# A change to a kernel

A Trainium2 kernel in Tile. Each change is traced through the code before it is run; then its result is given, and at the end why.

## The inputs

From the reference program:

~~~python
D_MODEL = 1024
BATCH = 1
SEQ = 256
DEPTH = 2
D_MIX = D_MODEL
HEAD_DIM = 64
DIFF_HEADS = D_MIX // 256
DIFF_QK_DIM = HEAD_DIM
DIFF_V_DIM = 2 * HEAD_DIM
DSA_HEADS = D_MIX // 256
DSA_DIM = HEAD_DIM
IDX_HEADS = D_MIX // 128
IDX_DIM = HEAD_DIM
FOX_HEADS = D_MIX // 256
FOX_DIM = HEAD_DIM
DIFF_WIDTH = DIFF_HEADS * DIFF_V_DIM
DSA_WIDTH = DSA_HEADS * DSA_DIM
FOX_WIDTH = FOX_HEADS * FOX_DIM
DSA_TOPK_MAX = 256
Q_BLOCK = 128
ROPE_THETA = 10000.0
LN_EPS = 1e-5
SUBLN_EPS = 1e-5
NEG_INF = -1e30
DEEPNORM_ALPHA = (2 * DEPTH) ** 0.25
DEEPNORM_BETA = (8 * DEPTH) ** -0.25
IDX_WEIGHT_SCALE = (IDX_HEADS * IDX_DIM) ** -0.5
VALUE_COLS = ('diff_v', 'dsa_v', 'fox_v')
IN_WIDTH = sum(n for _, n in IN_SPLITS)
CTX_LEN = 256
GRID_W = 64
EPS = 1e-6
D_CONV = 512
CONV_WIDTH = 31
GLA_HEADS = 4
GLA_DK = 64
GLA_DV = 128
GLA_QK = GLA_HEADS * GLA_DK
GLA_V = GLA_HEADS * GLA_DV
GLA_RANK = 16
GLA_GATE_NORM = 16.0
GLA_CHUNK = 64
ATT_HEADS = 8
ATT_KV_HEADS = 2
ATT_HD = 64
def setup_inputs(seed=0):
    out = dict(first_inputs(seed))
    for name, value in second_inputs(seed + 1).items():
        if name != "x":
            out[name + "_2"] = value
    return out
def setup_inputs(seed=0):
    import zlib
    import numpy as np
    out = dict(_drawn_inputs(seed))
    spreads = {}
    factors = {'b_f': 64.0,
     'lam_q1': 4.398,
     'lam_k1': 4.757,
     'lam_q2': 5.287,
     'g_subln': 8.0,
     'norm_g_2': 8.0,
     'b_mod_2': 6.679,
     'b_in_2': 8.0,
     'conv_dw_b_2': 8.0,
     'conv_ln_g_2': 8.0,
     'conv_ln_b_2': 8.0,
     'gla_b_gate_2': 8.0,
     'gla_norm_g_2': 8.0,
     'q_norm_g_2': 8.0,
     'k_norm_g_2': 8.0}
    for name, (base, spread) in spreads.items():
        noise = np.random.default_rng([zlib.crc32(name.encode()), seed]).standard_normal(out[name].shape)
        drawn = base * np.exp(spread * noise) if base else spread * noise
        out[name] = jnp.asarray(drawn.astype(out[name].dtype))
    for name, factor in factors.items():
        out[name] = (out[name] * factor).astype(out[name].dtype)
    return out
~~~

## The kernel

This version passes the check below. Parts that the changes do not touch are left out, as marked.

~~~python
import math
from contextlib import ExitStack
import numpy as np
import concourse.bass as bass
import concourse.tile as tile
from concourse import mybir
from concourse._compat import with_exitstack
F32 = mybir.dt.float32
F32R = mybir.dt.float32r
BF = mybir.dt.bfloat16
I32 = mybir.dt.int32
AF = mybir.ActivationFunctionType
# ... lines 13 to 58 left out
def bc(ap, shape):
    return ap.to_broadcast(shape)
# ... lines 61 to 127 left out
def split_out(g, hi, lo, src, scale=1.0, scalar_ap=None):
    nc = g.nc
    sc = scalar_ap if scalar_ap is not None else scale
    nc.scalar.activation(hi, src, AF.Copy if scalar_ap is None else AF.Identity, scale=sc)
    return nc.vector.scalar_tensor_tensor(lo, src, sc, hi.bitcast(F32), op0=OP.mult, op1=OP.subtract)
def softmax_rows(g, ps, nh, K, scale, name):
# ... lines 134 to 137 left out
    nc.vector.tensor_scalar(nb, mx, -scale, None, op0=OP.mult)
    return nb
def block1(g, l, xTh, xTl, xtok, W, last, extra=lambda c: None, pre_out=lambda: None, hold=None, each=lambda tb: None):
    nc, sp, pp = g.nc, g.sp, g.pp
    li = 0.8 - 0.6 * math.exp(-0.3 * l)
    P = lambda n: g.par(f'{n}{l}')
    idf, idb, msk = g.idf, g.idb, g.causal
    tbs = [slice(0, 128), slice(128, 256)]
    def gemm(key, n, post, nch=4, seq=False, fill=None):
        ps = [pp.tile([128, 512], F32, name=f'g{l}{key}{tb}', tag='gm', bufs=g.GM) for tb in range(2)]
        def part(tb, js):
            for j in js:
                wh, wl = W.get(f'{l}{key}{j}')
                nk = wh.shape[1]
                for kk in range(nk):
                    k = nk * j + kk
# ... lines 154 to 163 left out
    def rope(ps, c0, nh, dst, tb, name):
        src = ps[:, c0:c0 + 64 * nh].rearrange("p (h d) -> p h d", d=64)
        cos, sin = g.rope1[:, tb, 0, :], g.rope1[:, tb, 1, :]
        t = g.t2([128, 8, 64], name + 'rt')
        nc.vector.tensor_mul(t[:, :nh, 0:32], src[:, :, 32:64], sin[:, None, 0:32].to_broadcast([128, nh, 32]))
        nc.vector.tensor_mul(t[:, :nh, 32:64], src[:, :, 0:32], sin[:, None, 32:64].to_broadcast([128, nh, 32]))
        nc.vector.tensor_mul(dst, src, cos[:, None, :].to_broadcast([128, nh, 64]))
        nc.vector.tensor_add(dst, dst, t[:, :nh])
    def transp(src, n, dst, name, eng):
        ps = pp.tile([128, 4, 128], F32, name=name + 'tp', tag='at', bufs=g.AT)
        for i in range(n):
            nc.tensor.transpose(ps[:, i, :], src[:, i * 128:(i + 1) * 128], idf)
# ... lines 176 to 186 left out
    av = fvn[:, 768:896].rearrange("p (a b) -> p a b", a=2)
    selw = [fvn[:, 896 + 128 * i:1024 + 128 * i].bitcast(BF) for i in range(2)]
    ff = sp.tile([128, 2, 4], F32, name=f'ff{l}', tag='ff', bufs=1)
    def post_a(ps, tb):
        ra = g.t2([128, 8, 64], f'ra{l}{tb}')
        rope(ps, 0, 6, ra[:, 0:6], tb, f'a{l}{tb}')
        r2 = g.t2([128, 4, 64], f'rb{l}{tb}')
        nc.vector.tensor_copy(r2.rearrange("p (a b) d -> p a b d", a=2),
                              ra[:, 4:6, None, :].to_broadcast([128, 2, 2, 64]))
        nc.scalar.copy(av[:, tb, :], ps[:, 384:448])
        nc.vector.tensor_scalar(aw[:, tb, :], ps[:, 448:456], float(512 ** -0.5), None, op0=OP.mult)
        nc.vector.tensor_copy(ff[:, tb, :], ps[:, 456:460])
        pt = pp.tile([128, 4, 128], F32, name=f'at{l}{tb}', tag='at', bufs=g.AT)
        for i in range(2):
            nc.tensor.transpose(pt[:, i, :], ra[:, 2 * i:2 * i + 2, :].rearrange("p a d -> p (a d)"), idf)
        for i in range(2):
            nc.tensor.transpose(pt[:, 2 + i, :], r2[:, 2 * i:2 * i + 2, :].rearrange("p a d -> p (a d)"), idf)
        nc.scalar.copy(aT[:, :, tbs[tb]], pt)
    def post_rope(ps, tb, dst, nm):
        r = g.t2([128, 8, 64], f'{nm}{l}{tb}')
        rope(ps, 0, 8, r, tb, f'{nm}{l}{tb}')
        transp(r.rearrange("p h d -> p (h d)"), 4, dst[:, :, tbs[tb]], f'{nm}{l}{tb}', 'a')
    def idx_scores(tb):
        K = 128 * (tb + 1)
        acc = g.t2([128, 2, 256], f'ia{l}{tb}')
# ... lines 212 to 214 left out
        for hs in [range(p + o, p + o + 2 * hpb, 2) for o in range(0, 8, 2 * hpb) for p in range(2)]:
            ps = pp.tile([128, hpb, K], F32, name=f'is{l}{tb}{hs[0]}', tag='at', bufs=g.AT)
# ... lines 217 to 219 left out
            rl = g.t2([128, hpb, K], f'ir{l}{tb}{hs[0]}')
# ... lines 221 to 233 left out
        wk = g.t2([128, 2, 256], f'wk{l}{tb}')
# ... lines 235 to 245 left out
    def attend(tb, nh, score, v_of, width, name, out):
        K = 128 * (tb + 1)
        nk = tb + 1
        sums = sp.tile([128, nh], F32, name=name + 'su', tag='su', bufs=4)
        po = pp.tile([128, nh, width], F32, name=name + 'po', tag='at', bufs=g.AT)
        for hs in (range(0, nh, 2), range(1, nh, 2)):
            n, h0 = len(hs), hs[0]
            ps = pp.tile([128, n, K], F32, name=f'{name}s{h0}', tag='at', bufs=g.AT)
# ... lines 254 to 257 left out
            for j, h in enumerate(hs):
                nc.scalar.activation(e[:, j, :], ps[:, j, :], AF.Exp, bias=nb[:, j:j + 1], scale=0.125,
                                     accum_out=sums[:, h:h + 1])
            pT = pp.tile([128, n, nk, 128], F32, name=f'{name}t{h0}', tag='at', bufs=g.AT)
            for j in range(n):
                for b in range(nk):
                    nc.tensor.transpose(pT[:, j, b, :], e[:, j, tbs[b]], idf)
            eT = g.tq([128, n, nk, 128], f'{name}T{h0}')
            nc.scalar.copy(eT, pT)
            for j, h in enumerate(hs):
                for b in range(nk):
                    nc.tensor.matmul(po[:, h, :], eT[:, j, b, :], v_of(h, b), start=b == 0, stop=b == nk - 1)
        out(po, sums)
    def mask_causal(ps):
        nc.tensor.matmul(ps, idb, msk, start=False, stop=True)
    def dsa(tb, sel):
# ... lines 274 to 277 left out
        def out(po, sums):
            rc = sp.tile([128, 4], F32, name=f'drc{l}{tb}', tag='rc', bufs=4)
            nc.vector.reciprocal(rc, sums)
            nc.vector.tensor_mul(mixed[:, tb, 512:768].rearrange("p (h d) -> p h d", d=64), po,
                                 rc[:, :, None].to_broadcast([128, 4, 64]))
        attend(tb, 4, score, lambda h, b: av[:, b, :], 64, f'da{l}{tb}', out)
# ... lines 284 to 288 left out
    def scalars():
        lam = P('lam')
        ls = sp.tile([128, 2], F32, name=f'ls{l}', tag='ls', bufs=1)
        scr = g.t2([128, 64], f'lscr{l}')
# ... lines 293 to 303 left out
    def diff(tb, nlam):
        K, nk = 128 * (tb + 1), tb + 1
        po = pp.tile([128, 4, 128], F32, name=f'dfo{l}{tb}', tag='at', bufs=g.AT)
# ... lines 307 to 309 left out
        for h0 in range(0, 4, hpg):
            es, nbs = [], []
            for m in range(2):
                r = slice(64 * m, 64 * m + 64)
                ps = pp.tile([128, hpg, K], F32, name=f'df{l}{tb}{h0}{m}', tag='at', bufs=g.AT)
                for j in range(hpg):
                    for b in range(nk):
# ... lines 317 to 321 left out
                for j in range(hpg):
                    nc.scalar.activation(e[:, j, :], ps[:, j, :], AF.Exp, bias=nb[:, j:j + 1], scale=0.125,
# ... lines 324 to 326 left out
            nc.vector.reciprocal(rcs[:, hsl, :], sums[:, hsl, :])
            pT = pp.tile([128, hpg, nk, 128], F32, name=f'dft{l}{tb}{h0}', tag='at', bufs=g.AT)
            for j in range(hpg):
# ... lines 330 to 333 left out
                for b in range(nk):
                    nc.tensor.transpose(pT[:, j, b, :], es[0][:, j, tbs[b]], idf)
            eT = g.tq([128, hpg, nk, 128], f'dfT{l}{tb}{h0}')
            nc.scalar.copy(eT, pT)
            for j in range(hpg):
                h = h0 + j
                for b in range(nk):
                    nc.tensor.matmul(po[:, h, :], eT[:, j, b, :], dv[:, b, 128 * h:128 * h + 128], start=b == 0,
                                     stop=b == nk - 1)
        ss = sp.tile([128, 4], F32, name=f'dss{l}{tb}', tag='dss', bufs=2)
        sq = g.t2([128, 128], f'dsq{l}{tb}')
        for h in range(4):
            nc.scalar.activation(sq, po[:, h, :], AF.Square, scale=rcs[:, h, 0:1], accum_out=ss[:, h:h + 1])
# ... lines 347 to 349 left out
        nc.vector.tensor_mul(mixed[:, tb, 0:512].rearrange("p (h d) -> p h d", d=128), po,
                             f[:, :, None].to_broadcast([128, 4, 128]))
    def fox_gates():
        z = sp.tile([128, 8], F32, name=f'fz{l}', tag='fz', bufs=1)
        zf = z.rearrange("p (t h) -> p t h", t=2)
        nc.vector.tensor_add(zf, ff, P('bf')[:, None, :].to_broadcast([128, 2, 4]))
# ... lines 356 to 361 left out
        nc.vector.reciprocal(s, s)
# ... lines 363 to 371 left out
        ps = pp.tile([4, 256], F32, name=f'fc{l}', tag='at', bufs=g.AT)
# ... lines 373 to 376 left out
    def fox(tb):
# ... lines 378 to 383 left out
        def out(po, sums):
            rc = sp.tile([128, 4], F32, name=f'frc{l}{tb}', tag='rc', bufs=4)
            nc.vector.reciprocal(rc, sums)
            nc.vector.tensor_mul(mixed[:, tb, 768:1024].rearrange("p (h d) -> p h d", d=64), po,
                                 rc[:, :, None].to_broadcast([128, 4, 64]))
# ... lines 389 to 400 left out
    def silu(c, ps, tb):
        tg = g.t2([128, 512], f'tg{l}{c}{tb}')
        nc.scalar.activation(tg, ps, AF.Tanh, scale=0.5)
        nc.vector.scalar_tensor_tensor(gates[:, tb, 512 * c:512 * c + 512], tg, 1.0, ps, op0=OP.add, op1=OP.mult)
    def gate(c, tb):
        sg = gates[:, tb, 512 * c:512 * c + 512]
        nc.vector.tensor_mul(sg, sg, mixed[:, tb, 512 * c:512 * c + 512])
        pt = pp.tile([128, 4, 128], F32, name=f'mt{l}{c}{tb}', tag='at', bufs=g.AT)
        for i in range(4):
            nc.tensor.transpose(pt[:, i, :], sg[:, 128 * i:128 * i + 128], idf)
        split_out(g, mTh[:, 4 * c:4 * c + 4, tbs[tb]], mTl[:, 4 * c:4 * c + 4, tbs[tb]], pt, 0.5, sc['g'] if c == 0 else None)
# ... lines 412 to 454 left out
    def norm(tb):
        y = mixed[:, tb, :]
        nm = sp.tile([128, 1], F32, name=f'nm{l}{tb}', tag='nm', bufs=2)
        nc.vector.tensor_scalar(nm, s2[tb][:, 0:1], s2[tb][:, 1:2], -1.0 / 1024, op0=OP.add, op1=OP.mult)
        sq = g.t2([128, 1024], f'lsq{l}{tb}', BF)
# ... lines 460 to 462 left out
        for c in range(2):
            cs = slice(512 * c, 512 * c + 512)
            nc.vector.tensor_scalar(y[:, cs], y[:, cs], nm, r, op0=OP.add, op1=OP.mult)
            pt = pp.tile([128, 4, 128], F32, name=f'yt{l}{tb}{c}', tag='at', bufs=g.AT)
            for i in range(4):
                nc.tensor.transpose(pt[:, i, :], y[:, 512 * c + 128 * i:512 * c + 128 * i + 128], idf)
            ks = slice(4 * c, 4 * c + 4)
            if last:
                for i in range(4):
                    k = 4 * c + i
                    nc.scalar.activation(nxT[:, k, tbs[tb]], pt[:, i, :], AF.Identity, scale=lg[:, k:k + 1],
                                         bias=lb[:, k:k + 1])
            else:
                x32 = g.t2([128, 4, 128], f'x32{l}{tb}{c}')
                for i in range(4):
                    k = 4 * c + i
                    nc.vector.tensor_scalar(x32[:, i, :], pt[:, i, :], lg[:, k:k + 1], lb[:, k:k + 1],
# ... lines 480 to 511 left out
for _n, _w in (('val', 512), ('glu', 512), ('cg', 512), ('gq', 256), ('gk', 256), ('gv', 512), ('gg', 512), ('lf', 16),
               ('lb', 16), ('aq', 512), ('ak', 128), ('av', 128), ('ag', 512), ('m1', 1024), ('m2', 1024), ('m3', 1024)):
# ... lines 514 to 523 left out
def units_in2():
# ... lines 525 to 530 left out
    akv = [O2['ak'], (O2['lf'][0], 32), O2['av']]
# ... lines 532 to 555 left out
def mod_unit(g, l, W, c, whole=False):
    nc, sp, pp = g.nc, g.sp, g.pp
# ... lines 558 to 573 left out
    pt = pp.tile([128, 4, 2], F32, name=f'modt{l}{c}', tag='at', bufs=g.AT)
    for i in range(4):
        nc.tensor.matmul(pt[:, i, :], r[:, 128 * i:128 * i + 128], g.idf[0:2, 0:2] if whole else g.sel4, start=True, stop=True)
    nc.vector.tensor_add(g.mod[l][:, 4 * c:4 * c + 4, :], pt,
                         g.bmod[l][:, 4 * c:4 * c + 4, None].to_broadcast([128, 4, 2]))
    if c in (2, 3):
        k = slice(4 * (c - 2), 4 * (c - 2) + 4)
        nc.vector.scalar_tensor_tensor(g.modA[l][:, k], g.mod[l][:, 4 * c:4 * c + 4, :], 1.0,
                                       g.ng[l][:, k, None].to_broadcast([128, 4, 2]), op0=OP.add, op1=OP.mult)
def norm_prep(g, l, seqs, hT, a, n):
    nc, sp, pp = g.nc, g.sp, g.pp
    nm = f'np{l}{seqs[0][1]}{a}'
    nb, ns = n // 128, len(seqs)
    ss = pp.tile([128, ns * nb], F32, name=nm + 'ss', tag='at', bufs=g.AT)
    nk = 512 // n
    for j, (sT, w) in enumerate(seqs):
        pr = g.t2([128, 2, 256], f'{nm}pr{j}')
        for i in range(8 // nk):
            q = g.t2([128, nk, n], f'{nm}q{j}{i}')
            nc.scalar.activation(q, sT[:, nk * i:nk * i + nk, a:a + n], AF.Square)
            p = pr[:, i % 2, 0:n]
            if i < 2:
                nc.vector.tensor_add(p, q[:, 0], q[:, 1])
            else:
                nc.vector.tensor_add(q[:, 0], q[:, 0], q[:, 1])
                nc.vector.tensor_add(p, p, q[:, 0])
            if nk == 4:
                nc.vector.tensor_add(q[:, 2], q[:, 2], q[:, 3])
                nc.vector.tensor_add(p, p, q[:, 2])
        for b in range(nb):
            c = nb * j + b
            for i in range(2):
                nc.tensor.matmul(ss[:, c:c + 1], pr[:, i, 128 * b:128 * b + 128], g.ones[:, 0:1], start=i == 0, stop=i == 1)
    y = rsqrt(g, ss, ns * nb, 1.0 / 1024, 1e-6, nm)
    rb = pp.tile([128, ns * n], F32, name=nm + 'rb', tag='at', bufs=g.AT)
    for c in range(ns * nb):
        nc.tensor.matmul(rb[:, 128 * c:128 * c + 128], y[:, c:c + 1].to_broadcast([128, 128]), g.idf, start=True, stop=True)
    for j, (sT, w) in enumerate(seqs):
        ts = slice(256 * w + a, 256 * w + a + n)
        for k in range(0, 8, nk):
            x = g.t2([128, nk, n], f'{nm}x{j}{k}')
            for i in range(nk):
                sh = g.mod[l][:, k + i, w:w + 1]
                hh, hl = (t[(k + i) // 4][:, (k + i) % 4, ts] for t in hT)
                nc.vector.scalar_tensor_tensor(x[:, i], sT[:, k + i, a:a + n], g.modA[l][:, k + i, w:w + 1],
                                               rb[:, n * j:n * j + n], op0=OP.mult, op1=OP.mult)
                nc.scalar.activation(hh, x[:, i], AF.Identity, bias=sh)
                nc.vector.scalar_tensor_tensor(hl, x[:, i], sh, hh.bitcast(F32), op0=OP.add, op1=OP.subtract)
def new_hT(g, l):
    return [[g.k8([128, 4, 512], f'hT{s}{i}_{l}', F32R) for i in range(2)] for s in 'hl']
def block2(g, l, hT, res_of, W, out=None, fill=lambda i: None):
    nc, sp, pp = g.nc, g.sp, g.pp
    full = l == 0
    T0, NT = (0, 512) if full else (256, 256)
    TB = range(4) if full else range(2, 4)
    tks = slice(T0, 512)
    idf = g.idf
    b_all, hb = g.bin[l], g.hbin[l]
    blk = lambda n, i: slice(BLK[n] + i, BLK[n] + i + 1)
    t2 = lambda nm, w=512, dt=F32: g.t2([128, w], f'{nm}_{l}', dt)
    k8 = lambda nm, sh, dt=F32: g.k8(sh, f'{nm}_{l}', dt)
    tgt = lambda nm: sp.tile([128, NT], F32, name=f'{nm}_{l}', tag='tg', bufs=TG)
    hTh, hTl = hT
    def fm(key, ts=tks):
        wh, wl = W.get(f'{l}{key}')
        n = ts.stop - ts.start
        ps = pp.tile([128, 512], F32, name=f'f{l}{key}', tag='gm', bufs=g.GM)
        for k in range(8):
            mm3(nc, ps[:, :n], wh[:, k], wl[:, k], hTh[k // 4][:, k % 4, ts], hTl[k // 4][:, k % 4, ts], k == 0, k == 7)
        return ps[:, :n]
    def tm(key, nch, tbs, n, post, seq=False):
        ps = {tb: pp.tile([128, 512], F32, name=f't{l}{key}{tb}', tag='gm', bufs=g.GM) for tb in tbs}
        def part(tb, js):
            c = slice(128 * tb, 128 * tb + 128)
            for j in js:
                wh, wl = W.get(f'{l}{key}{j}')
                for kk in range(wh.shape[1]):
                    k = (3 if nch == 3 else 2) * j + kk
                    mm3(nc, ps[tb][:, :n], hTh[k // 4][:, k % 4, c], hTl[k // 4][:, k % 4, c], wh[:, kk], wl[:, kk],
                        k == 0, k == 7)
        h = 0 if seq else nch // 2
        for j in range(h):
            for tb in tbs:
                part(tb, [j])
        for tb in tbs:
            part(tb, range(h, nch))
            post(ps[tb][:, :n], tb)
    def row(nm, n, parts=128):
        t = sp.tile([parts, n], F32, name=f'{nm}_{l}', tag='row', bufs=g.ROW)
        g.after(nc.sync.dma_start(t, g.rowsrc[nm](l)), W.last)
# ... lines 664 to 671 stand in the diff
    nc.gpsimd.memset(lrT[32:33, :], 1.0)
    qtok = k8('qtok', [128, NT // 128, 512])
    rs = sp.tile([128, 4, 8], F32, name=f'rs{l}', tag='rs', bufs=1)
    def qk_sq(src, nh, ss, nm):
        sq = t2(nm + 'sq', 64 * nh)
        nc.scalar.activation(sq, src, AF.Square)
        nc.vector.tensor_reduce(ss, sq.rearrange("p (h d) -> p h d", d=64), axis=AX.X, op=OP.add)
    def rope2(x, nh, tb, which, nm):
        cos, sin = g.rope2[l][:, which, 0, tb], g.rope2[l][:, which, 1, tb]
        t = t2(nm + 'rt', 64 * nh)
        v5 = lambda a: a.rearrange("p (h a f d) -> p h a f d", a=2, f=2, d=16)
        s4 = sin.rearrange("p (a f d) -> p a f d", a=2, f=2)
        for f in range(2):
            nc.vector.tensor_mul(v5(t)[:, :, :, f, :], v5(x)[:, :, :, 1 - f, :],
                                 s4[:, None, :, f, :].to_broadcast([128, nh, 2, 16]))
        x3 = x.rearrange("p (h d) -> p h d", d=64)
        nc.vector.tensor_mul(x3, x3, cos[:, None, :].to_broadcast([128, nh, 64]))
        nc.vector.tensor_add(x, x, t)
    def gain(x, nh, which):
        x3 = x.rearrange("p (h d) -> p h d", d=64)
        nc.vector.tensor_mul(x3, x3, g.qkg[l][:, which, None, :].to_broadcast([128, nh, 64]))
    kss = sp.tile([128, 8], F32, name=f'kss{l}', tag='kss', bufs=1)
    kbs = []
    def post_k(ps, tb):
        kl = t2(f'kb{tb}', 160)
        nc.vector.tensor_add(kl, ps[:, 0:160], akvb[:, 0:160])
        nc.vector.tensor_add(av2[:, tb, :, 0:64], ps[:, 160:288].rearrange("p (a d) -> p a d", a=2),
                             akvb[:, 160:288].rearrange("p (a d) -> p a d", a=2))
        kb = kl[:, 0:128]
        pt = pp.tile([32, 128], F32, name=f'lrt{l}{tb}', tag='at', bufs=g.AT)
        nc.tensor.transpose(pt, kl[:, 128:160], idf)
        nc.scalar.copy(lrT[0:32, 128 * tb:128 * tb + 128], pt)
        qk_sq(kb, 2, kss[:, 2 * tb:2 * tb + 2], f'k{tb}')
        ksl = kss[:, 2 * tb:2 * tb + 2]
        ky = rsqrt(g, ksl, 2, 1.0 / 64, 1e-6, f'kn{l}{tb}')
        k3 = kb.rearrange("p (h d) -> p h d", d=64)
        nc.vector.tensor_mul(k3, k3, ky[:, :, None].to_broadcast([128, 2, 64]))
        if tb < 2:
            gain(kb, 2, 1)
        else:
            rope2(kb, 2, tb - 2, 1, f'k{tb}')
        kd = t2(f'kd{tb}', 256)
        nc.vector.tensor_copy(kd.rearrange("p (a b d) -> p a b d", a=2, b=2), k3[:, :, None, :].to_broadcast([128, 2, 2, 64]))
        pt = pp.tile([128, 2, 128], F32, name=f'akt{l}{tb}', tag='at', bufs=g.AT)
        for i in range(2):
            nc.tensor.transpose(pt[:, i, :], kd[:, 128 * i:128 * i + 128], idf)
        ts = slice(128 * tb, 128 * tb + 128)
        nc.scalar.copy(k12[:, 0, :, ts], pt)
        nc.scalar.copy(k12[0:64, 1, :, ts], pt[0:64])
        nc.vector.tensor_sub(k12[64:128, 0, :, ts], pt[64:128], k12[64:128, 0, :, ts].bitcast(F32))
    def post_q(ps, tb):
        qb = t2(f'qb{tb}')
        nc.vector.tensor_add(qb, ps, aqb)
        qsl = rs[:, tb, :]
        qk_sq(qb, 8, qsl, f'q{tb}')
        y = rsqrt(g, qsl, 8, 1.0 / 64, 1e-6, f'qn{l}{tb}')
        nc.vector.tensor_scalar(qsl, y, 0.125, None, op0=OP.mult)
        if tb < 2:
            gain(qb, 8, 0)
        else:
            rope2(qb, 8, tb - 2, 0, f'q{tb}')
        nc.vector.tensor_mul(qtok[:, tb - TB[0]].rearrange("p (h d) -> p h d", d=64), qb.rearrange("p (h d) -> p h d", d=64),
                             qsl[:, :, None].to_broadcast([128, 8, 64]))
    aoT = k8('aoT', [128, 4, NT])
    tm('AKV', 3, (0, 1), 288, post_k)
    fill(0)
    tm('AKV', 3, (2, 3), 288, post_k, seq=full)
    if full:
        tm('AQ', 4, (0, 1), 512, post_q)
    tm('AQ', 4, (2, 3), 512, post_q, seq=full)
    NS = NT // 256
    upad, ucv = [], []
    for i in range(4):
        pv = fm(f'Va{i}')
        pg = fm(f'Vb{i}')
        up = sp.tile([128, NS, 286], F32, name=f'up{l}{i}', tag='up', bufs=g.UP)
        upad.append(up)
        nc.gpsimd.memset(up[:, :, 0:15], 0.0)
        nc.gpsimd.memset(up[:, :, 271:286], 0.0)
        tg = tgt(f'vt{i}')
        nc.scalar.activation(tg, pg, AF.Tanh, scale=0.5, bias=hb[:, blk('glu', i)])
        nc.vector.tensor_scalar(tg, tg, 0.5, 0.5, op0=OP.mult, op1=OP.add)
        nc.vector.scalar_tensor_tensor(up[:, :, 15:271], pv.rearrange("p (s t) -> p s t", t=256),
                                       b_all[:, blk('val', i)], tg.rearrange("p (s t) -> p s t", t=256), op0=OP.add,
                                       op1=OP.mult)
    dw = g.dw[l]
    def conv_taps():
        for i in range(4):
            ucv.append(sp.tile([128, NT], F32, name=f'ucv{l}{i}', tag='up', bufs=g.UP))
            o = ucv[i].rearrange("p (s t) -> p s t", t=256)
            for j in range(31):
                src = upad[i][:, :, j:j + 256]
                if j == 0:
                    yield nc.vector.tensor_scalar(o, src, dw[:, i, 0:1], g.dwb[l][:, i:i + 1], op0=OP.mult, op1=OP.add)
                else:
                    yield nc.vector.scalar_tensor_tensor(o, src, dw[:, i, j:j + 1], o, op0=OP.mult, op1=OP.add)
    taps = conv_taps()
    def some_taps(n, anchor):
        for _ in range(n):
            t = next(taps, None)
            if t is not None:
                g.after(t, anchor)
    def scores(tb, kv):
        nm = f'at{l}{tb}{kv}'
        K = 256 if tb < 2 else 512
        q = qtok[:, tb - TB[0]].rearrange("p (h d) -> p h d", d=64)
        qd = g.t2([128, 4, 2, 64], nm + 'qd')
        nc.scalar.copy(qd, q[:, 4 * kv:4 * kv + 4, None, :].to_broadcast([128, 4, 2, 64]))
        pq = pp.tile([128, 4, 128], F32, name=nm + 'q', tag='at', bufs=g.AT)
        for h in range(4):
            nc.tensor.transpose(pq[:, h, :], qd[:, h].rearrange("p a d -> p (a d)"), idf)
        q1 = g.tq([128, 4, 128], nm + 'q1', F32R)
        q2 = g.tq([128, 4, 128], nm + 'q2', F32R)
        nc.scalar.copy(q1, pq)
        nc.vector.tensor_sub(q2[0:64], pq[0:64], q1[0:64].bitcast(F32))
        mx = sp.tile([128, 4], F32, name=nm + 'mx', tag='mx', bufs=6)
        yield q1, q2
        n = 512 // K
        for h in range(0, 4, n):
            ps = pp.tile([128, n, K], F32, name=f'{nm}s{h}', tag='at', bufs=g.AT)
            for j in range(n):
                nc.tensor.matmul(ps[:, j, :], q1[:, h + j, :], k12[:, 0, kv, 0:K], start=True, stop=False)
                nc.tensor.matmul(ps[:, j, :], q2[0:64, h + j, :], k12[0:64, 1, kv, 0:K], start=False, stop=True)
            nc.vector.tensor_reduce(mx[:, h:h + n], ps, axis=AX.X, op=OP.max)
            if h + n < 4:
                yield
        ms = sp.tile([128, 2, 4], F32R, name=nm + 'ms', tag='nb', bufs=6)
        nc.vector.tensor_scalar(ms[:, 0], mx, -1.0, None, op0=OP.mult)
        nc.vector.scalar_tensor_tensor(ms[:, 1], mx, -1.0, ms[:, 0].bitcast(F32), op0=OP.mult, op1=OP.subtract)
        pm = pp.tile([8, 128], F32, name=nm + 'mt', tag='at', bufs=g.AT)
        nc.tensor.transpose(pm, ms.bitcast(F32).rearrange("p a h -> p (a h)"), idf)
        some_taps(TAPS[l], nc.vector.tensor_mul(q2[64:72], pm[:, None, :].to_broadcast([8, 4, 128]),
                                                g.hm[0:8, :, None].to_broadcast([8, 4, 128])))
        yield
# ... lines 806 to 812 stand in the diff
            nc.tensor.matmul(pe, k12[:, 0, kv, bs], q1, start=True, stop=False)
# ... lines 814 to 827 stand in the diff
        nxt = scores(tb, kv)
        qs = next(nxt)
        for st in range(4):
            next(prev, None)
            next(nxt, None)
        prev = weigh(tb, kv, *qs)
    for _ in prev:
        pass
    qkT = k8('qkT', [128, 4, 512])
    for mb in range(2):
        ps = fm(f'GK{mb}', ts=slice(0, 512))
        nc.scalar.activation(qkT[:, 2 + mb, :], ps, AF.Identity, bias=b_all[:, blk('gk', mb)])
    for mb in range(2):
        ps = fm(f'GQ{mb}')
        nc.scalar.activation(qkT[:, mb, tks], ps, AF.Identity, scale=0.125, bias=g.bq8[l][:, mb:mb + 1])
    gv = k8('gv', [128, 4, 512])
    for t in ((0, 1), (2, 3)):
        tm('GV', 4, t, 512, lambda ps, tb: nc.vector.tensor_add(gv[:, tb, :], ps, gvb), seq=t[0] == 0)
    st2 = g.t2([128, 2, 2, 128], f'sts{l}')
    sts = [st2[:, d] for d in range(2)]
    def gla(part):
        need_o = full or part == 1
        tsl = slice(256 * part, 256 * part + 256)
        gw = k8(f'gw{part}', [128, 2048]) if part else gw0
        of = gw[:, 0:1024].rearrange("p (t h e) -> p t h e", t=2, h=4)
        la = [t2(f'la{part}{tb}') for tb in range(2)]
        me = [t2(f'me{part}{tb}') for tb in range(2)]
        for tb in range(2):
            z = pp.tile([128, 512], F32, name=f'z{l}{part}{tb}', tag='at', bufs=g.AT)
            c = 256 * part + 128 * tb
            nc.tensor.matmul(z, lrT[:, c:c + 128], wup, start=True, stop=True)
            nc.vector.tensor_scalar(la[tb], z, 0.0, None, op0=OP.min)
            nc.vector.scalar_tensor_tensor(me[tb], la[tb], 2.0, z, op0=OP.mult, op1=OP.subtract)
            ex = nc.scalar.activation(me[tb], me[tb], AF.Exp)
        for tb in range(2):
            ln = nc.scalar.activation(me[tb], me[tb], AF.Ln, bias=1.0)
            g.after(ln, ex)
            nc.vector.tensor_sub(la[tb], la[tb], me[tb])
        for d in range(2):
            nm = f'gl{l}{part}{d}'
            cum = pp.tile([128, 2, 256], F32, name=nm + 'cum', tag='at', bufs=g.AT)
            for pr in range(2):
                for tb in range(2):
                    c0 = 256 * d + 128 * pr
                    nc.tensor.matmul(cum[:, pr, 128 * tb:128 * tb + 128], la[tb][:, c0:c0 + 128], g.gmask[:, d, :],
                                     start=True, stop=True)
            last = sp.tile([128, 2, 4], F32, name=nm + 'last', tag='glast', bufs=2)
            cum4 = cum.rearrange("p r (c t) -> p r c t", t=64)
            nc.vector.tensor_copy(last, cum4[:, :, :, 0 if d else 63])
            dec = sp.tile([128, 2, 4], F32, name=nm + 'dec', tag='gdec', bufs=2)
            nc.scalar.activation(dec, last, AF.Exp, scale=1.0 / 16)
            r3 = lambda t: t.rearrange("p (r t) -> p r t", r=2)
            ks = t2(nm + 'ks')
            nc.vector.tensor_sub(ks.rearrange("p (r c t) -> p r c t", r=2, c=4),
                                 last[:, :, :, None].to_broadcast([128, 2, 4, 64]), cum4)
            nc.scalar.activation(ks, ks, AF.Exp, scale=1.0 / 16)
            nc.vector.tensor_mul(r3(ks), r3(ks), qkT[:, 2:4, tsl])
            if need_o:
                qi, ki = r3(t2(nm + 'qi')), r3(t2(nm + 'ki'))
                nc.scalar.activation(qi, cum, AF.Exp, scale=1.0 / 16)
                nc.scalar.activation(ki, cum, AF.Exp, scale=-1.0 / 16)
                nc.vector.tensor_mul(qi, qi, qkT[:, 0:2, tsl])
                nc.vector.tensor_mul(ki, ki, qkT[:, 2:4, tsl])
            pt = pp.tile([128, 2, 2, 128], F32, name=nm + 'ktp', tag='at', bufs=g.AT)
            for tb in range(2):
                for pr in range(2):
                    nc.tensor.transpose(pt[:, tb, pr, :], r3(ks)[:, pr, 128 * tb:128 * tb + 128], idf)
            kt = t2(nm + 'kt').rearrange("p (a b c) -> p a b c", a=2, b=2)
            nc.scalar.copy(kt, pt)
            pc = [pp.tile([128, 2, 2, 128], F32, name=f'{nm}c{par}', tag='at', bufs=g.AT) for par in range(2)]
            for par in range(2):
                r = slice(64 * par, 64 * par + 64)
                for tb in range(2):
                    for h in range(4):
                        pr, hf = divmod(h, 2)
                        nc.tensor.matmul(pc[par][64 * hf:64 * hf + 64, tb, pr, :], kt[r, tb, pr, 64 * hf:64 * hf + 64],
                                         gv[r, 2 * part + tb, 128 * h:128 * h + 128], start=True, stop=True)
            order = [3, 2, 1, 0] if d else [0, 1, 2, 3]
            S = gw[:, 1024:1792].rearrange("p (i r e) -> p i r e", i=3, r=2)
            before = [sts[d] if part else None] + [S[:, i] for i in range(3)]
# ... lines 908 to 921 left out
            for hf in range(2):
                pa = pp.tile([128, 4, 128], F32, name=f'{nm}a{hf}', tag='at', bufs=g.AT)
# ... lines 924 to 928 left out
                a = t2(f'{nm}am{hf}').rearrange("p (a c) -> p a c", a=4)
                nc.vector.tensor_mul(a, pa, g.gmask[:, d, None, :].to_broadcast([128, 4, 128]))
                am.append(a)
            for hf in range(2):
                po = pp.tile([128, 2, 2, 128], F32, name=f'{nm}o{hf}', tag='at', bufs=g.AT)
                r = slice(64 * hf, 64 * hf + 64)
                for tb in range(2):
                    for pr in range(2):
                        h = 2 * pr + hf
                        nc.tensor.matmul(po[:, tb, pr, :], am[hf][:, 2 * tb + pr, :],
                                         gv[:, 2 * part + tb, 128 * h:128 * h + 128], start=True, stop=True)
                        for cp in range(2):
                            c = 2 * tb + cp
                            S0 = before[order.index(c)]
                            if S0 is not None:
                                nc.tensor.matmul(po[64 * cp:64 * cp + 64, tb, pr, :], qi[r, pr, 64 * c:64 * c + 64],
                                                 S0[r, pr, :], start=False, stop=True, skip_group_check=True)
                dst = of.rearrange("p t (r f) e -> p t r f e", f=2)[:, :, :, hf, :]
                if d == 0:
                    nc.scalar.copy(dst, po)
                else:
                    nc.vector.tensor_add(dst, dst, po)
        if not need_o:
            return
        nm = f'gn{l}{part}'
        ss = sp.tile([128, 8], F32, name=nm + 'ss', tag='gss', bufs=2)
        sq = t2(nm + 'sq', 128)
# ... lines 956 to 958 left out
        for tb in range(2):
            nc.vector.tensor_mul(of[:, tb], of[:, tb], y[:, 4 * tb:4 * tb + 4, None].to_broadcast([128, 4, 128]))
            pt = pp.tile([128, 4, 128], F32, name=f'{nm}t{tb}', tag='at', bufs=g.AT)
            for h in range(4):
                nc.tensor.transpose(pt[:, h, :], of[:, tb, h, :], idf)
            c = 256 * part + 128 * tb - T0
            nc.scalar.activation(goT[:, :, c:c + 128], pt, AF.Copy, scale=g.ggn[l])
    def gate_split(n, src, scale, q, yh, yl):
        for f in range(4):
# ... lines 968 to 970 left out
            nc.scalar.activation(tg, ps, AF.Tanh, scale=0.5, bias=hb[:, blk(n, f)])
# ... lines 972 to 979 left out
            some_taps(TAPG, split_out(g, yh[:, f, :], yl[:, f, :], tg, scale))
    def yk8(n):
        return [k8(f'y{s}{n}', [128, 4, NT], F32R) for s in 'hl']
    def branch(bi, n, o, yh, yl, ntaps):
        for i in range(4):
            for mb in range(2):
# ... lines 986 to 988 left out
                nc.scalar.activation(tg, pm, AF.Tanh, scale=0.5, bias=hb[:, blk(n, f)])
# ... lines 990 to 1007 left out
    def conv_finish():
# ... lines 1009 to 1011 left out
        for tb in range(NT // 128):
            pt = pp.tile([128, 4, 128], F32, name=f'cvt{l}{tb}', tag='at', bufs=g.AT)
            for f in range(4):
                nc.tensor.transpose(pt[:, f, :], ucv[f][:, 128 * tb:128 * tb + 128], idf)
            st = sp.tile([128, 6], F32, name=f'cvs{l}{tb}', tag='cvs', bufs=4)
            nc.vector.bn_stats(st, pt.rearrange("p f t -> p (f t)"))
# ... lines 1018 to 1020 left out
            n = t2(f'cvn{tb}')
            nc.vector.tensor_scalar(n, pt.rearrange("p f t -> p (f t)"), mv[:, 0:1], y, op0=OP.subtract, op1=OP.mult)
            ns.append(n)
        for f in range(4):
            pt = pp.tile([128, NT], F32, name=f'cvb{l}{f}', tag='at', bufs=g.AT)
            for tb in range(NT // 128):
                nc.tensor.transpose(pt[:, 128 * tb:128 * tb + 128], ns[tb][:, 128 * f:128 * f + 128], idf)
            tz = t2(f'cvz{f}', NT)
            nc.scalar.activation(tz, pt, AF.Tanh, scale=g.hclg[l][:, f:f + 1], bias=g.hclb[l][:, f:f + 1])
            nc.vector.tensor_scalar(ucv[f], pt, g.clg[l][:, f:f + 1], g.clb[l][:, f:f + 1], op0=OP.mult, op1=OP.add)
# ... lines 1031 to 1036 left out
    gate_split('ag', lambda f: aoT[:, f, :], 1.0, q, yh, yl)
# ... lines 1038 to 1056 left out
    for f in range(8):
        wh, wl = W.get(f'{l}o{f}')
        ps = pp.tile([128, 512], F32, name=f'po{l}{f}', tag='gm', bufs=g.GM)
# ... lines 1060 to 1123 left out
def rowpar(inp):
    out = [inp['ln_g'][0], inp['ln_b'][0]]
    b = inp['b_in_2']
    for l in range(2):
        out += [b[l][O2['gv'][0]:][:512], b[l][O2['aq'][0]:][:512], b[l][O2['ak'][0]:][:128], b[l][O2['lf'][0]:][:32],
                b[l][O2['av'][0]:][:128]]
# ... lines 1130 to 1155 left out
    for nm, w in lst:
# ... lines 1157 to 1161 left out
def setup(ctx, tc, ins):
# ... lines 1163 to 1165 left out
    cp = g.cp = ctx.enter_context(tc.tile_pool(name="cst", bufs=1))
    g.pp = ctx.enter_context(tc.tile_pool(name="psum", bufs=4, space=PSUM))
    sp = g.sp = ctx.enter_context(tc.tile_pool(name="act", bufs=1))
    g.GM, g.AT, g.RAW, g.WB, g.ROW, g.K8, g.T2, g.UP, g.TE, g.TQ = KN
# ... lines 1170 to 1172 left out
    g.t2 = lambda shape, name, dt=F32: sp.tile(shape, dt, name=name, tag='t2', bufs=g.T2)
    g.dram = ctx.enter_context(tc.tile_pool(name="dram", bufs=1, space=bass.MemoryType.DRAM))
    nosync = mybir.DependencyInfo(mybir.DependencyClass.NoSync, mybir.DependencyReason.DATA)
    g.after = lambda a, b: tc.add_manual_dep(a.ins, b.ins.name, nosync, reason="one engine, this order")
# ... lines 1177 to 1179 left out
    g.idf, g.ones, g.sel4, g.hm = v['ident'], v['ones'], v['sel4'][0:4], v['hm']
# ... lines 1181 to 1184 left out
def setup1(g, ins, W):
    nc = g.nc
    v = {}
    def load(nm, lst, more=0):
# ... lines 1189 to 1195 left out
    nc.vector.tensor_copy(g.idb, g.idf)
# ... lines 1197 to 1208 left out
    g.lnrow = ins['rowp'][0:2048][None, :].to_broadcast([128, 2048])
def setup_mod(g, ins, W):
    nc, cp = g.nc, g.cp
    pt = cp.tile([128, width(PAR2)], F32, name="par2")
    d = nc.sync.dma_start(pt, ins['par2'])
    if W.loads:
        g.after(d, W.last)
    v = views(pt, PAR2)
# ... lines 1217 to 1223 left out
    nc.scalar.activation(t, v['cc'], AF.Tanh, scale=0.5)
# ... lines 1225 to 1230 left out
def setup2(g, ins):
# ... lines 1232 to 1251 left out
    for i, (n, o, w) in enumerate((('gvb', 0, 512), ('aqb', 512, 512), ('akvb', 1024, 288))):
        g.rowsrc[n] = lambda l, o=o, w=w: rp[2048 + 1312 * l + o:2048 + 1312 * l + o + w][None, :].to_broadcast([128, w])
    g.rowsrc['wup'] = lambda l: ins['wup'][l]
def rope2_tables(g, l):
    nc = g.nc
    r = g.t2([128, 2, 2, 2, 64], f'rope2_{l}')
# ... lines 1258 to 1287 left out
    for w, nm, kk in (('wc', 'oc', 4), ('wg', 'og', 4), ('wa', 'oa', 4), ('wo', 'o', 8)):
# ... lines 1289 to 1294 left out
def program(ctx, tc, ins, out, parts=(1, 2)):
# ... lines 1296 to 1314 left out
    for l in range(2):
        t2 = tables2(ins, l)
        o = [t2[f'{l}{k}'] for k in ORDER2]
# ... lines 1318 to 1325 left out
    def loaded(src, nm, key=None):
# ... lines 1327 to 1349 left out
    else:
        g.load_cst()
        nc.vector.tensor_copy(g.idb, g.idf)
# ... lines 1353 to 1370 left out
def kernel(**inputs):
# ... lines 1372 to 1376 left out
    ins = {k[3:-5]: nc.dram_tensor(k, a.shape, mybir.dt.from_np(a.dtype), kind="ExternalInput").ap()
# ... lines 1378 to 1384 left out
~~~

## The check

Each version is built for the chip and then run in the instruction-level simulator with its race detector on. The run must end, and the outputs must be finite and agree with the reference within bounds. A version can fail by a data race, a semaphore race, a deadlock, NaN or inf, wrong values, a read of memory that it has not written, or a refusal by the build. The simulator fills memory that was never written with NaN and refuses most reads of bytes that still belong to an earlier tile. Tile gives a tile its slot at its first write; tiles of one tag take their slots in the order in which the code first writes them, while other ready work may be reordered; a deadlock over slots is found when the kernel is built.

## Change 1, to the kernel above

~~~diff
--- before.py
+++ after.py
@@ -664,8 +664,8 @@
         return t
     akvb, aqb, gvb, wup = row('akvb', 288), row('aqb', 512), row('gvb', 512), row('wup', 512, 33)
     av = k8('av', [128, 2048])
-    av2 = av[:, 0:1024].rearrange("p (t a d) -> p t a d", t=4, a=2)
-    nc.gpsimd.memset(av2[:, :, :, 64:128], 2.0)
+    av2 = av[:, 0:528].rearrange("p (t a d) -> p t a d", t=4, a=2)
+    nc.gpsimd.memset(av2[:, :, :, 64:65], 1.0)
     k12 = k8('k12', [128, 2, 2, 512], F32R)
     nc.vector.tensor_copy(k12[64:72, 1], g.ones[64:72, 0:1, None].to_broadcast([8, 2, 512]))
     lrT = sp.tile([33, 512], F32, name=f'lrT{l}', tag='lrT', bufs=1)
@@ -806,7 +806,7 @@
     def weigh(tb, kv, q1, q2):
         nm = f'at{l}{tb}{kv}'
         nk = 2 if tb < 2 else 4
-        po = pp.tile([128, 4, 128], F32, name=nm + 'po', tag='at', bufs=g.AT)
+        po = pp.tile([128, 4, 66], F32, name=nm + 'po', tag='at', bufs=g.AT)
         for b in range(nk):
             bs = slice(128 * b, 128 * b + 128)
             pe = pp.tile([128, 4, 128], F32, name=f'{nm}e{b}', tag='at', bufs=g.AT)
@@ -814,14 +814,20 @@
             nc.tensor.matmul(pe, k12[0:72, 1, kv, bs], q2[0:72], start=False, stop=True)
             e = g.te([128, 4, 128], f'{nm}x{b}')
             nc.scalar.activation(e, pe, AF.Exp)
-            nc.tensor.matmul(po, av2[:, b, kv, :], e, start=b == 0, stop=b == nk - 1)
+            for h in range(4):
+                nc.tensor.matmul(po[:, h, 0:65], e[:, h, :], av2[:, b, kv, 0:65], start=b == 0, stop=b == nk - 1,
+                                 skip_group_check=True)
             if b < nk - 1:
                 yield
-        rc = t2(nm + 'rc').rearrange("p (h t) -> p h t", t=128)
-        nc.vector.reciprocal(rc[0:64], po[64:128])
+        rc = sp.tile([128, 4, 1], F32, name=nm + 'rc', tag='rc', bufs=4)
+        nc.vector.reciprocal(rc, po[:, :, 64:65])
+        o = t2(nm + 'o', 256)
+        nc.vector.tensor_mul(o.rearrange("p (h d) -> p h d", d=64), po[:, :, 0:64], rc.to_broadcast([128, 4, 64]))
+        pt = pp.tile([128, 2, 128], F32, name=nm + 'ot', tag='at', bufs=g.AT)
+        for i in range(2):
+            nc.tensor.transpose(pt[:, i, :], o[:, 128 * i:128 * i + 128], idf)
         c = 128 * tb - T0
-        for f in range(2):
-            nc.vector.tensor_mul(aoT[64 * f:64 * f + 64, 2 * kv:2 * kv + 2, c:c + 128], po[0:64, f::2, :], rc[0:64, f::2, :])
+        nc.scalar.activation(aoT[:, 2 * kv:2 * kv + 2, c:c + 128], pt, AF.Copy, scale=0.5)
         yield
     prev = iter(())
     for tb, kv in [(tb, kv) for tb in TB for kv in range(2)]:
~~~

### Trace

1. The diff in order.
 - `av2`: the view shrinks from 0:1024 to 0:528 of `av` (4·2·66 = 528). The ones column becomes 64:65 = 1.0, where 64:128 = 2.0 stood.
 - `po`: PSUM tile [128,4,66] F32, tag 'at', was [128,4,128].
 - The P·V matmul: one matmul of 512 columns becomes four per key block, on `po[:, h, 0:65]`, with the operands swapped and `skip_group_check=True`.
 - Normalisation: new `rc` [128,4,1], tag 'rc'; new `o` in 't2' (256 columns); new PSUM tile `pt` [128,2,128]; two transposes; one ScalarE copy with scale 0.5 into `aoT`.

2. Who writes `av2`? `post_k` writes `av2[:, tb, :, 0:64]` for tb 0..3, and the memset writes column 64 for all t and a. The matmul reads 0:65. Column 65 is never written, but nothing reads it. For `po`, columns 0:65 of each head are written, while reads take 0:64 and 64:65. No unwritten byte is reached.

3. Are the new matmul's shapes right? `e[:, h, :]` is [128 keys, 128 queries] and stationary; `av2[:, b, kv, 0:65]` is [128 keys, 65] and moving. The output is 128 queries × 65, which matches `po[:, h, 0:65]`. `po` takes 4·66·4 = 1056 bytes per partition, inside one 2 KiB bank. Head h starts at byte 264h: 0, 264, 528, 792. All are multiples of 4, and no output crosses a bank. The shapes close.

4. The accumulation flags need a hand run. The lines are `for h in range(4): nc.tensor.matmul(po[:, h, 0:65], ..., start=b == 0, stop=b == nk - 1, skip_group_check=True)`, with b outside and h inside. All four heads' groups are therefore open at once in the same bank and the same four quadrants. The Trainium skill's PSUM page says a matmul that opens a group clears the has_written bits of the whole 2 KiB bank on the quadrants it writes, not only of its own columns. It also says a later non-opening matmul overwrites where the bit is clear.
 - b=0, h=0: bits of the bank cleared, bits of columns 0..64 set, data V0 for head 0.
 - b=0, h=1: bits of the bank cleared again, head 0's included; bits of columns 66..130 set.
 - b=0, h=2: cleared again; bits of columns 132..196 set.
 - b=0, h=3: cleared again; only bits of columns 198..262 remain set. The data of heads 0..2 still stand, with their bits clear.
 - b=1, h=0: start is False and the bits are clear, so block 1's product overwrites block 0's and the bits are set.
 - b=1, h=1 and h=2: the same overwrite.
 - b=1, h=3: the bits are set, so it adds correctly.
 - b=2, b=3 (nk=4): every bit is set, so all heads add.
 Result for nk=4: heads 0, 1, 2 hold blocks 1+2+3, and head 3 holds 0+1+2+3. For nk=2 (tb 0 and 1, in layer 0): heads 0, 1, 2 hold block 1 only.

5. Could something between the trips restore the sum? The `yield` after each b lets `scores` run, but its PSUM tiles are other tiles, and two live tiles do not share a bank. Matmuls complete in program order on TensorE, and Tile keeps the matmuls into the one bank of `po` in queue order as traced, so the sequence of step 4 holds on every schedule. `skip_group_check=True` by its name removes the complaint about overlapping groups and does not alter the bits. The printed `gla` code also uses that flag, but there the opening matmul on `po[:, tb, pr, :]` is followed at once by its own additions, before the next (tb, pr) opens. That order survives the bank-wide clear, and the new one does not.

6. Does the normalisation hide the loss? The ones column sits in the same group, so its sum loses block 0 as well. Heads 0..2 become a softmax over the remaining keys: for tb=0 that is keys 128..255 instead of 0..255. The weights add up to one but are spread over other values of V, so the output is a different average. This hits three heads of each kv group: six of eight heads, at every tb, in both layers.

7. Can the shortened denominator reach zero? `mx` is the maximum over all K keys, block 0 included. If a row's maximum lies in block 0 and every other key is roughly 90 or more below it, all remaining exponentials underflow, `nc.vector.reciprocal(rc, po[:, :, 64:65])` gives inf, and 0·inf gives NaN. The inputs multiply `q_norm_g_2` and `k_norm_g_2` by 8, which widens the scores. The base draws of those gains are left out, so the gap cannot be formed. This stays a possible second outcome, while the wrong average is certain.

8. Is the rest of the output path right? Old: `aoT[64f:64f+64, 2kv+j]` took head 2j+f times 1/(2·sum). New: `o` holds head h at columns 64h, and transpose i takes columns 128i..128i+127, which are heads 2i and 2i+1, landing on partitions 0..63 and 64..127 of chunk 2kv+i. That is the same layout, and scale 0.5 replaces the 2.0 column. The two opening transposes share one bank, but neither accumulates, so the bit clears do no harm.

9. Engine legality and slots. `tensor_mul` has one PSUM input (`po`) and one SBUF input (`rc`), inside the one-PSUM-input limit. The ScalarE copy reads PSUM and writes SBUF. Tag 'rc' carries [128,4] tiles with bufs=4 in block 1, and 16 bytes fits. `pt` needs an 'at' slot at its first transpose; `po`'s last reader is the multiply, which precedes the transposes and does not wait on `pt`. Earlier `pe` tiles are freed by their Exp. No cycle shows. `o` is no larger than the `rc` t2 tile it replaces. Tile orders the cross-engine accesses, so no race follows.

10. Weighing. One fault is certain on every schedule: block 0 of keys is dropped for heads 0..2 through the bank-wide clear at b=0. An underflowing denominator is a possible extra and depends on the data. Layout, scale, slots and operands close. The forecast is finite outputs beyond the bounds.

Verdict before the run: it gives wrong values (chance of passing: 3 in 100).

### Result

The version produced NaN or inf.

~~~text
NonfiniteError: at000rc_4862 has 128 nonfinite elements, 0.390625%
~~~

## Trying a fix

Step 4's repeated bank clears remove block 0, giving step 7's zero denominator. In `at000rc`, the message's 128 elements at 0.390625% imply 32768, the size of `rc.to_broadcast([128, 4, 64])`: two infinite reciprocals, each read 64 times. Only head 0 at `b == 0` may open the bank.

~~~diff
--- before.py
+++ after.py
@@ -816,5 +816,5 @@
             nc.scalar.activation(e, pe, AF.Exp)
             for h in range(4):
-                nc.tensor.matmul(po[:, h, 0:65], e[:, h, :], av2[:, b, kv, 0:65], start=b == 0, stop=b == nk - 1,
+                nc.tensor.matmul(po[:, h, 0:65], e[:, h, :], av2[:, b, kv, 0:65], start=b == 0 and h == 0, stop=b == nk - 1,
                                  skip_group_check=True)
             if b < nk - 1:
~~~

Head 0 clears the bank once. Heads 1 to 3 then overwrite disjoint columns whose bits are clear, and later key blocks add. Each denominator includes its maximum key again, so it stays away from zero. Slots and sizes do not change. The remaining risk is that the single clear must precede the other heads in TensorE queue order, or that a smaller numerical fault was hidden. Chance of passing: 90 in 100.

The patched version passed the check.

The run confirms that clearing the bank once removes the nonfinite values and brings the outputs within bounds; the patched version was not run on a chip. It cures the fault, adds no order and gives up no part of the change. "two infinite reciprocals" is the likely reading only: the message counts nonfinite elements and does not print `rc`. "Only head 0 at `b == 0` may open the bank" is too narrow: zeroing `po` first and opening no group would also serve.

## Why change 1 failed

The deciding rule is the bank-wide clear of an opening matmul, from the Trainium skill's PSUM page. Before the change, one matmul per key block wrote all 512 columns of `po`, so the bank held a single group and its one opening cleared nothing that was still needed. By the same page trn2 clears bank-wide without raising an error, so a chip would also lose block 0 of heads 0 to 2; not run.

The trace in hindsight. Steps 4 and 5 hold and decide the case. Step 10 went wrong in ranking the outcome: "The forecast is finite outputs beyond the bounds". Step 6's "The weights add up to one" assumed a nonzero denominator in every row. Step 7 raised the underflow, then set it aside because the base gains are left out.

The printed code gave more. `'q_norm_g_2': 8.0` and `'k_norm_g_2': 8.0` likely multiply the scores by 64 for tb<2, through `gain(qb, 8, 0)` and `gain(kb, 2, 1)`; the lines that fill `g.qkg` are left out. The lost block leaves 3·128 = 384 shortened denominators in each (tb, kv), and layer 0 has 8 such pairs. One underflow among them is enough, and it is met at `rc`, before any output is compared. The exact gap still needs the base draws, but NaN or inf deserved the first rank.

The pass of the patched version shows no second fault under this check.

To carry over. When matmul groups interleave in one PSUM bank and quadrant, check that no `start` comes while another group there holds a partial sum that it has still to add to. For groups on disjoint columns, one `start` on the first matmul issued there serves; on trn2, so does zeroing the region first and using no `start`. If a lost block also feeds a softmax denominator whose maximum was taken over all keys, test for underflow to zero before forecasting merely wrong values.
